# A change to a kernel

A Trainium2 kernel in Tile for eight cores. Each change is traced through the code before it is run; then its result is given, and at the end why.

## The inputs

From the reference program:

~~~python
D_MODEL = 1024
BATCH = 1
SEQ = 256
DEPTH = 2
D_FF = 2816
A_GROUPS = 4
A_GROUP_DIM = 128
A_WIDTH = A_GROUPS * A_GROUP_DIM
SGU_CHUNK = 128
B_HEADS = 8
HEAD_DIM = 64
B_WIDTH = B_HEADS * HEAD_DIM
MIX_WIDTH = A_WIDTH + B_WIDTH
IN_WIDTH = 2 * A_WIDTH + 3 * B_WIDTH
DILATED_BRANCHES = ((128, 1), (512, 4), (2048, 16))
HALF_STEPS = 64
ATT_BLOCK = 64
ROPE_THETA = 10000.0
POOL_WINDOWS = (2, 4, 8, 16)
POOL_GROUP_DIM = D_MODEL // len(POOL_WINDOWS)
N_EVEN = (DEPTH + 1) // 2
N_ODD = DEPTH // 2
RMS_EPS = 1e-6
NEG_BIG = -1e30
kernel_name = 'hybrid_sgu_dilated_pool_encoder'
_drawn_inputs = setup_float32
def setup_float32(seed: int = 0) -> dict:
    key = jax.random.key(0)
    ks = jax.random.split(key, 20)
    def nrm(k, shape, sc):
        return jax.random.normal(k, shape, jnp.float32) * sc
    def gain(k, shape):
        return 1.0 + 0.02 * jax.random.normal(k, shape, jnp.float32)
    return {
        'x': nrm(ks[0], (BATCH, SEQ, D_MODEL), 1.0),
        'ffn1_norm': gain(ks[1], (DEPTH, D_MODEL)),
        'ffn1_w_gate': nrm(ks[2], (DEPTH, D_MODEL, D_FF), D_MODEL ** -0.5),
        'ffn1_w_up': nrm(ks[3], (DEPTH, D_MODEL, D_FF), D_MODEL ** -0.5),
        'ffn1_w_down': nrm(ks[4], (DEPTH, D_FF, D_MODEL), D_FF ** -0.5),
        'mix_norm': gain(ks[5], (DEPTH, D_MODEL)),
        'even_w_in': nrm(ks[6], (N_EVEN, D_MODEL, IN_WIDTH), D_MODEL ** -0.5),
        'sgu_norm': gain(ks[7], (N_EVEN, A_GROUPS, A_GROUP_DIM)),
        'sgu_w_spatial': nrm(ks[8], (N_EVEN, A_GROUPS, SGU_CHUNK, SGU_CHUNK), SGU_CHUNK ** -0.5),
        'sgu_b_spatial': 1.0 + 0.1 * jax.random.normal(ks[9], (N_EVEN, A_GROUPS, SGU_CHUNK), jnp.float32),
        'attn_q_norm': gain(ks[10], (N_EVEN, HEAD_DIM)),
        'attn_k_norm': gain(ks[11], (N_EVEN, HEAD_DIM)),
        'even_w_out': nrm(ks[12], (N_EVEN, MIX_WIDTH, D_MODEL), MIX_WIDTH ** -0.5),
        'pool_w_group': nrm(ks[13], (N_ODD, len(POOL_WINDOWS), POOL_GROUP_DIM, POOL_GROUP_DIM), POOL_GROUP_DIM ** -0.5),
        'pool_scale': gain(ks[14], (N_ODD, D_MODEL)),
        'ffn2_norm': gain(ks[15], (DEPTH, D_MODEL)),
        'ffn2_w_gate': nrm(ks[16], (DEPTH, D_MODEL, D_FF), D_MODEL ** -0.5),
        'ffn2_w_up': nrm(ks[17], (DEPTH, D_MODEL, D_FF), D_MODEL ** -0.5),
        'ffn2_w_down': nrm(ks[18], (DEPTH, D_FF, D_MODEL), D_FF ** -0.5),
    }
def setup_float32(seed=0):
    import zlib
    import numpy as np
    out = dict(_drawn_inputs(seed))
    spreads = {}
    factors = {'ffn1_norm': 4.648,
     'mix_norm': 2.925,
     'sgu_norm': 7.097,
     'attn_q_norm': 8.0,
     'attn_k_norm': 8.0,
     'pool_scale': 5.034,
     'ffn2_norm': 6.144}
    for name, (base, spread) in spreads.items():
        noise = np.random.default_rng([zlib.crc32(name.encode()), seed]).standard_normal(out[name].shape)
        drawn = base * np.exp(spread * noise) if base else spread * noise
        out[name] = __import__('jax').numpy.asarray(drawn.astype(out[name].dtype))
    for name, factor in factors.items():
        out[name] = (out[name] * factor).astype(out[name].dtype)
    return out
def setup_inputs():
    return {k: jnp.asarray(v).astype(jnp.bfloat16) for k, v in setup_float32(0).items()}
~~~

## The kernel

This version passes the check below. Parts that the changes do not touch are left out, as marked.

~~~python
import math
import numpy as np
import ml_dtypes
import concourse.bass as bass
from concourse import mybir
BF = mybir.dt.bfloat16
F32 = mybir.dt.float32
ALU = mybir.AluOpType
ACTF = mybir.ActivationFunctionType
G = [list(range(8))]
SPLIT_R = {("f0", 1), ("m0", 0)}
ALL = ("core_a", "core_b", "hbm")
D = 1024
S = 256
FF = 352
EPS = 1e-6
WINDOWS = (2, 4, 8, 16)
TA = 120
TQ = 68
TB = 2 * TQ
MS = ((0, 128), (128, 128), (256, 96))
def input_shard_spec():
# ... lines 23 to 34 left out
def _attn_bias():
    i = np.arange(S)[:, None]
    j = np.arange(S)[None, :]
    c = np.zeros((S, S))
    for dil in (1, 4, 16):
        c += ((i - j) % dil == 0) & (np.abs(i - j) <= 64 * dil)
    b = np.where(c > 0, 8.0 * np.log(np.maximum(c, 1)), -1e30).astype(np.float32)
    return b.reshape(2, 128, S).transpose(1, 0, 2).copy()
def _rope():
    pos = np.arange(S, dtype=np.float32)
    inv = (10000.0 ** (-np.arange(0, 64, 2, dtype=np.float32) / 64)).astype(np.float32)
    ang = (pos[:, None] * inv[None, :]).astype(np.float32)
    ang = np.concatenate([ang, ang], -1)
    cos, sin = np.cos(ang), np.sin(ang)
    sin[:, :32] *= -1
    t = np.stack([cos, sin], 1).astype(np.float32)
    return t.reshape(2, 128, 2, 64).transpose(1, 0, 2, 3).copy()
def _pool_tables():
    T = np.zeros((4, S, S), np.float32)
    for g, win in enumerate(WINDOWS):
        lo = win // 2
        hi = win - 1 - lo
        for t in range(S):
            a, b = max(t - lo, 0), min(t + hi + 1, S)
            T[g, a:b, t] += 1.0 / (b - a)
            T[g, t, t] -= 1.0
    return T.astype(ml_dtypes.bfloat16)
def kernel(tc, ins, outs):
    nc = tc.nc
    out = outs[0]
    vec, act, pool, pe, sp = nc.vector, nc.scalar, nc.gpsimd, nc.tensor, nc.sync
    bias_t = nc.inline_tensor(_attn_bias(), name="attn_bias")
    rope_t = nc.inline_tensor(_rope(), name="rope_tab")
    pool_t = nc.inline_tensor(_pool_tables(), name="pool_tab")
    ident_t = nc.inline_tensor(np.eye(128, dtype=ml_dtypes.bfloat16), name="ident_bf")
    ET = mybir.EngineType
    with (
        tc.sbuf_pool(name="w", bufs=1) as wp,
        tc.sbuf_pool(name="x", bufs=1) as xp,
        tc.sbuf_pool(name="t", bufs=3) as tp,
        tc.psum_pool(name="pg", bufs=2) as pgu,
        tc.psum_pool(name="pd", bufs=1) as pdn,
        tc.psum_pool(name="pm", bufs=3) as pms,
        tc.psum_pool(name="pf", bufs=1) as pfl,
        tc.manual_schedule(engines={ET.PE, ET.DVE, ET.Activation, ET.Pool, ET.SP}),
    ):
        def W(shape, name, dt=BF):
            return wp.tile(shape, dt, name=name)
        def after(ins, *deps):
            for d in deps:
                tc.add_manual_dep(ins.ins, d.ins.name, mybir.DependencyInfo(mybir.DependencyClass.Sync, mybir.DependencyReason.DATA), reason="pace")
# ... lines 86 to 103 left out
        sp.dma_start(out=xtok[:, 0, :], in_=ins["x"][0, 0:128, :])
        act.dma_start(out=ident[:], in_=ident_t[:, :])
        act.dma_start(out=gr0[:], in_=ins["ffn1_norm"][0, :].rearrange("(k p) -> k p", p=128))
        def table(func):
            act.activation(dummy[:], neghalf[:], func)
# ... lines 109 to 165 left out
        chunk_i = iter(chunks)
        def release(n, dep):
            for j in range(n):
                c = next(chunk_i, None)
                if c is None:
                    return
                d = sp.dma_start(out=c[0], in_=c[1])
                if j == 0:
                    after(d, dep)
        agx, ssg, rcv = {}, {}, {}
        for st in ("f0", "m0", "f1", "f2", "m1", "f3"):
            for h in range(2):
                last = (st, h) == ("f3", 1)
                if st != "f0":
                    agx[st, h] = xp.tile([128, 8, TB if last else 128], BF, name=f"agx_{st}{h}")
                    ssg[st, h] = xp.tile([TQ, 8, 2] if last else [128, 8, 1], F32, name=f"ssg_{st}{h}")
                if st != "m1" and not last:
                    rcv[st, h] = xp.tile([128, 2, 8, 64] if (st, h) in SPLIT_R else [128, 8, 128], BF, name=f"rcv_{st}{h}")
        rcvl = [xp.tile([128, 8, TQ], BF, name=f"rcvl{q}") for q in range(2)]
        fin = [xp.tile([128, 8, 128], BF, name="fin0")] + [xp.tile([TQ, 8, 128], BF, name=f"fin1{q}") for q in range(2)]
        shared = [t[:] for t in (*agx.values(), *ssg.values(), *rcv.values(), *rcvl, *fin)]
        def xa(st, h, k):
            return agx[st, h][:, k, :]
        xl = xp.tile([128, TB], F32, name="xl")
        xres = [xp.tile([128, 128], F32, name="xres0")[:], xl[:, 128 - TA:]]
# ... lines 191 to 195 left out
        psw = pfl.tile([128, 512], F32, name="psf")
        for i in range(6):
            pe.matmul(psw[:], warm[:, 0:128], warm[:], start=True, stop=True)
        def rstd(ss_ap, n, name, cols=1):
            m = tp.tile([128, cols], F32, name=f"ms_{name}")
            if n == 1:
                vec.tensor_scalar(out=m[:], in0=ss_ap, scalar1=EPS, scalar2=None, op0=ALU.add)
            else:
                vec.tensor_scalar(out=m[:], in0=ss_ap, scalar1=1.0 / n, scalar2=EPS, op0=ALU.mult, op1=ALU.add)
            r = tp.tile([128, cols], F32, name=f"r_{name}")
            pool.tensor_tensor(out=r[:], in0=m[:], in1=neghalf[:].to_broadcast([128, cols]), op=ALU.pow)
            return m, r
        rts, mss = {}, {}
        def rt_step(st, h):
            m = tp.tile([128, 1], F32, name="ms_rtok")
            j = tp.tile([128, 8], F32, name="ssj")
            vec.tensor_tensor_reduce(out=j[:], in0=ssg[st, h][:, :, 0], in1=ones8[:], scale=1.0 / D, scalar=EPS, op0=ALU.mult, op1=ALU.add, accum_out=m[:])
            r = tp.tile([128, 1], F32, name="r_rtok")
            pool.tensor_tensor(out=r[:], in0=m[:], in1=neghalf[:], op=ALU.pow)
            mss[st, h], rts[st, h] = m, r
        psg = pms.tile([128, 8], BF, name="psm")
        pe.transpose(psg[:], gr0[:], ident[0:8, 0:8])
        vec.tensor_copy(out=gT0[:], in_=psg[:])
        vec.tensor_copy(out=identf[:], in_=ident[:])
        vec.tensor_scalar(out=ident2[:], in0=ident[:], scalar1=2.0, scalar2=None, op0=ALU.mult)
        x0 = [xp.tile([128, 8, 128], BF, name=f"x0{h}") for h in range(2)]
        def x_tr(h, psT):
            for k in range(8):
                pe.transpose(psT[k // 4][:, k % 4, :], xtok[:, h, k * 128:(k + 1) * 128], ident[:])
        def x_evac(h, psT):
# ... lines 226 to 230 left out
            junk = tp.tile([128, D], BF, name="junk")
            ss0 = tp.tile([128, 1], F32, name="ss0")
# ... lines 233 to 237 left out
        pA = [pms.tile([128, 4, 128], BF, name="psm") for _ in range(2)]
# ... lines 239 to 242 left out
        def rope_tables():
            for h in range(2):
                def r(c, a, b):
                    return rope[:, h, c, a:b].unsqueeze(1).to_broadcast([128, 2, b - a])
                pool.tensor_tensor(out=gc[:, h], in0=qkn[:], in1=r(0, 0, 64), op=ALU.mult)
                pool.tensor_tensor(out=gs[:, h, :, 0:32], in0=qkn[:, :, 32:64], in1=r(1, 0, 32), op=ALU.mult)
                pool.tensor_tensor(out=gs[:, h, :, 32:64], in0=qkn[:, :, 0:32], in1=r(1, 32, 64), op=ALU.mult)
        with tc.collective(replica_groups=G, shared_outs=shared, sems=56) as cc:
            sem_i = iter(cc.sems)
            def allgather(dst, src, pat):
                s = next(sem_i)
                inc = cc.remote_dma_broadcast_einops(dst, src, remote_sem=s, repeat=pat)
                cc.wait_inc(s, inc, acquire=[dst])
            def alltoall(dst, src):
                s = next(sem_i)
                inc = cc.remote_dma_broadcast_einops(dst, src, remote_sem=s, rearrange="R p S f -> S p R f")
                cc.wait_inc(s, inc, acquire=[dst])
            last_evac = [None]
            def evac(ps2, st, h, rel=0):
                snd = tp.tile([128, 8, 128], BF, name="snd")
                vec.tensor_copy(out=snd[:, 0:4, :], in_=ps2[0][:])
                i = act.copy(out=snd[:, 4:8, :], in_=ps2[1][:])
                alltoall(rcv[st, h][:], snd[:])
                last_evac[0] = i
                release(rel, i)
            def evac_split(ps2, st, h):
                for q in range(2):
                    t = slice(q * 64, q * 64 + 64)
                    snd = tp.tile([128, 8, 64], BF, name="snds")
                    vec.tensor_copy(out=snd[:, 0:4, :], in_=ps2[0][:, :, t])
                    last_evac[0] = act.copy(out=snd[:, 4:8, :], in_=ps2[1][:, :, t])
                    alltoall(rcv[st, h][:, q], snd[:])
            class Tail:
                def __init__(self, st, nst, h, half, rel):
                    self.a = (st, nst, h, half, rel)
                def red1(self):
                    st, nst, h, half, rel = self.a
                    self.ps = pms.tile([128, 128], F32, name="psm")
                    pe.matmul(self.ps[:], (ident2 if half else identf)[:], xres[h], start=True, stop=False)
                def red2(self):
                    st, nst, h, half, rel = self.a
                    for r in range(8):
                        pe.matmul(self.ps[:], ident[:], rcv[st, h][:, r, :], start=False, stop=(r == 7))
                def red(self):
                    self.red1()
                    self.red2()
                def sx(self, send=True):
                    st, nst, h, half, rel = self.a
                    c = gcol[nst]
                    sx = tp.tile([128, 128], BF, name="sx")
                    i = vec.tensor_scalar(out=sx[:], in0=self.ps[:], scalar1=(gTh if half else gT)[:, c:c + 1], scalar2=None, op0=ALU.mult)
                    self.sxt, self.sxi = sx, i
                    if send:
                        self.send()
                def send(self):
                    st, nst, h, half, rel = self.a
                    allgather(agx[nst, h][:], self.sxt[:], "R p f -> S p R f")
                    release(rel[0], self.sxi)
                def xr(self):
                    st, nst, h, half, rel = self.a
                    vec.tensor_scalar(out=xres[h], in0=self.ps[:], scalar1=0.5 if half else 1.0, scalar2=None, op0=ALU.mult)
                def sq(self, src=None):
                    st, nst, h, half, rel = self.a
                    self.sqt = tp.tile([128, 128], BF, name="sq")
                    if src is None:
                        act.activation(self.sqt[:], self.ps[:], ACTF.Square, scale=0.5 if half else 1.0)
                    else:
                        act.activation(self.sqt[:], src, ACTF.Square)
                def t1(self):
                    self.red()
                    self.sx()
                    self.sq()
                    self.xr()
                def t1s(self):
                    self.red()
                    self.sq()
                    self.sx(False)
                    self.xr()
                def pre(self):
                    h, c = self.a[2], gcol[self.a[1]]
                    self.xg = tp.tile([128, 128], F32, name="xg")
                    pool.tensor_scalar(out=self.xg[:], in0=xres[h], scalar1=gT[:, c:c + 1], scalar2=None, op0=ALU.mult)
                def ta(self):
                    st, nst, h, half, rel = self.a
                    c = gcol[nst]
                    self.ps = pms.tile([128, 128], F32, name="psm")
                    for r in range(8):
                        pe.matmul(self.ps[:], ident[:], rcv[st, h][:, r, :], start=(r == 0), stop=(r == 7))
                    sx = tp.tile([128, 128], BF, name="sx")
                    i = vec.scalar_tensor_tensor(out=sx[:], in0=self.ps[:], scalar=(gTh if half else gT)[:, c:c + 1], in1=self.xg[:], op0=ALU.mult, op1=ALU.add)
                    allgather(agx[nst, h][:], sx[:], "R p f -> S p R f")
                    release(rel[0], i)
                def tb(self):
                    st, nst, h, half, rel = self.a
                    vec.scalar_tensor_tensor(out=xres[h], in0=self.ps[:], scalar=0.5 if half else 1.0, in1=xres[h], op0=ALU.mult, op1=ALU.add)
                def tc(self):
                    self.sq(xres[self.a[2]])
                def t2(self):
                    st, nst, h, half, rel = self.a
                    ps = pms.tile([128, 1], F32, name="psm")
                    pe.matmul(ps[:], self.sqt[:], ones_bf[:, 0:1], start=True, stop=True)
                    s1 = tp.tile([128, 1], F32, name="s1")
                    i = act.copy(out=s1[:], in_=ps[:])
                    allgather(ssg[nst, h][:], s1[:], "R p f -> S p R f")
                    release(rel[1], i)
            class TailS(Tail):
                def red1(self):
                    st, nst, h, half, rel = self.a
                    self.ps = [pms.tile([128, 64], F32, name="psm") for _ in range(2)]
                    self.sxt = tp.tile([128, 128], BF, name="sx")
                    self.sqt = tp.tile([128, 128], BF, name="sq")
                    for q in range(2):
                        pe.matmul(self.ps[q][:], (ident2 if half else identf)[:], xres[h][:, q * 64:q * 64 + 64], start=True, stop=False)
                def red2(self):
                    st, nst, h, half, rel = self.a
                    for q in range(2):
                        for r in range(8):
                            pe.matmul(self.ps[q][:], ident[:], rcv[st, h][:, q, r, :], start=False, stop=(r == 7))
                def sx(self, send=True):
                    st, nst, h, half, rel = self.a
                    c = gcol[nst]
                    for q in range(2):
                        self.sxi = vec.tensor_scalar(out=self.sxt[:, q * 64:q * 64 + 64], in0=self.ps[q][:], scalar1=(gTh if half else gT)[:, c:c + 1], scalar2=None, op0=ALU.mult)
                        if send:
                            self.sendq(q)
                def sendq(self, q):
                    st, nst, h, half, rel = self.a
                    allgather(agx[nst, h][:, :, q * 64:q * 64 + 64], self.sxt[:, q * 64:q * 64 + 64], "R p f -> S p R f")
                def send(self):
                    self.sendq(0)
                    self.sendq(1)
                def sq(self):
                    st, nst, h, half, rel = self.a
                    for q in range(2):
                        act.activation(self.sqt[:, q * 64:q * 64 + 64], self.ps[q][:], ACTF.Square, scale=0.5 if half else 1.0)
                def xr(self):
                    st, nst, h, half, rel = self.a
                    for q in range(2):
                        vec.tensor_scalar(out=xres[h][:, q * 64:q * 64 + 64], in0=self.ps[q][:], scalar1=0.5 if half else 1.0, scalar2=None, op0=ALU.mult)
            def fill(n, w=512):
                ps = pfl.tile([128, 512], F32, name="psf")
                for _ in range(n):
                    pe.matmul(ps[:, 0:w], warm[:, 0:128], warm[:, 0:w], start=True, stop=True)
            class Glu:
                def __init__(self, rt, hT):
                    self.rt, self.hT, self.h = rt, hT, {}
                def mul(self, m, gate, up):
                    pm = MS[m][1]
                    sg = tp.tile([128, 128], F32, name="sg")
                    act.activation(sg[:, :pm], gate, ACTF.Silu, scale=self.rt[:])
                    hh = tp.tile([128, 128], BF, name="hh")
                    self.i = vec.scalar_tensor_tensor(out=hh[:, :pm], in0=up, scalar=self.rt[:], in1=sg[:, :pm], op0=ALU.mult, op1=ALU.mult)
                    self.h[m] = hh
                def tr(self, m, eng):
                    pm = MS[m][1]
                    ps = pms.tile([128, 128], BF, name="psm")
                    pe.transpose(ps[:pm, :], self.h[m][:, :pm], ident[:])
                    (vec.tensor_copy if eng is vec else act.copy)(out=self.hT[:pm, m, :], in_=ps[:pm, :])
            class Down:
                def __init__(self, wd, hT, last, ps=None):
                    self.wd, self.hT, self.last = wd, hT, last
                    self.ps = ps or [pdn.tile([128, 4, 128], F32, name=f"psd{i}") for i in range(2)]
                def k(self, k, i, js=range(4)):
                    pm = MS[k][1]
                    if self.last:
                        pe.matmul(self.ps[i][:].rearrange("p a b -> p (a b)"), self.hT[:pm, k, :], self.wd[:pm, k, i * 512:(i + 1) * 512], start=(k == 0), stop=(k == 2))
                    else:
                        for j in js:
                            c = (4 * i + j) * 128
                            pe.matmul(self.ps[i][:, j, :], self.wd[:pm, k, c:c + 128], self.hT[:pm, k, :], start=(k == 0 and j == 0), stop=(k == 2), skip_group_check=True)
            def ffn_half(st, i, h, hooks, rel, last=False, late=False):
                wgu, wd = ffw[i][:2]
                hT = tp.tile([128, 3, 128], BF, name="hT")
                def hook(n):
                    for f in hooks.get(n, ()):
                        f()
                g = None
                for m, (mo, pm) in enumerate(MS):
                    if m == 2:
                        gp, up = pgu.tile([128, 128], F32, name="psgu"), pfl.tile([128, 128], F32, name="psf")
                        for q, ps in ((0, gp), (1, up)):
                            for k in range(8):
                                pe.matmul(ps[:, :pm], xa(st, h, k), wgu[:, k, q, mo:mo + pm], start=(k == 0), stop=(k == 7))
                                if q == 0:
                                    hook((m, k))
                            if q == 0:
                                hook("g2")
                                if not late:
                                    g.tr(1, vec)
                        gate, up = gp[:, :pm], up[:, :pm]
                    else:
                        ps = pgu.tile([128, 2, 128], F32, name="psgu")
                        for k in range(8):
                            pe.matmul(ps[:, :, :pm], xa(st, h, k), wgu[:, k, :, mo:mo + pm], start=(k == 0), stop=(k == 7))
                            hook((m, k))
                            if k == 3 and m == 0:
                                if (st, h) not in rts:
                                    rt_step(st, h)
                                g = Glu(rts[st, h], hT)
                        gate, up = ps[:, 0, :pm], ps[:, 1, :pm]
                    if m == 1:
                        g.tr(0, vec)
                    g.mul(m, gate, up)
                hook("m2")
                d = Down(wd, hT, last)
                d.k(0, 0)
                if late:
                    g.tr(1, vec)
                d.k(0, 1)
                hook("d00")
                if not late:
                    d.k(1, 0)
                hook("d0")
                g.tr(2, vec)
                if late:
                    d.k(1, 0)
                d.k(1, 1)
                hook("d1")
                d.k(2, 0)
                d.k(2, 1)
                hook("d2")
                if (st, h) in SPLIT_R:
                    evac_split(d.ps, st, h)
                else:
                    evac(d.ps, st, h, rel)
                hook("post")
            pB = [pdn.tile([128, 4, 128], BF, name=f"psd{i}") for i in range(2)]
            x_tr(1, pB)
            x_evac(1, pB)
            wgu, wd = ffw[0][:2]
            pf = [[pgu.tile([128, FF], F32, name="psgu") for _ in range(2)], [pms.tile([128, FF], F32, name="psm"), pfl.tile([128, FF], F32, name="psf")]]
            def f0_gu(h, c, ks=(0, 1)):
                for k in (2 * c + e for e in ks):
                    for q in range(2):
                        pe.matmul(pf[h][q][:], x0[h][:, k, :], wgu[:, k, q, :], start=(k == 0), stop=(k == 7))
            gl = [Glu(rts["f0", h], tp.tile([128, 3, 128], BF, name="hT")) for h in range(2)]
            def f0_mul(h, m):
                mo, pm = MS[m]
                gl[h].mul(m, pf[h][0][:, mo:mo + pm], pf[h][1][:, mo:mo + pm])
            f0_gu(0, 0)
            f0_gu(0, 1)
            f0_gu(1, 0)
            px = pdn.tile([128, 264], BF, name="psd0")
# ... lines 486 to 505 left out
            f0_mul(1, 1)
            dA = Down(wd, gl[0].hT, False)
            dA.k(0, 0)
            dA.k(0, 1)
            f0_mul(1, 2)
            table(ACTF.Gelu)
            dA.k(1, 0)
            dA.k(1, 1)
# ... lines 514 to 517 left out
            gl[1].tr(2, vec)
            evac(dA.ps, "f0", 0)
            dB = Down(wd, gl[1].hT, False, [pgu.tile([128, 4, 128], F32, name="psgu") for _ in range(2)])
            for k in range(3):
                dB.k(k, 0)
                dB.k(k, 1)
            evac_split(dB.ps, "f0", 1)
            rope_tables()
            tA, tB = Tail("f0", "m0", 0, True, (0, 0)), TailS("f0", "m0", 1, True, (0, 14))
            qT = [xp.tile([64, 128], F32, name=f"qT{h}") for h in range(2)]
            kT = [xp.tile([64, 128], F32, name=f"kT{h}") for h in range(2)]
            vv = [xp.tile([128, 64], BF, name=f"vv{h}") for h in range(2)]
            fr = [{"ab": xp.tile([128, 128], BF, name=f"ab{h}")} for h in range(2)]
            def m0_qkv(h):
                psz = pgu.tile([128, 128], F32, name="psgu")
                for k in range(8):
                    pe.matmul(psz[:], xa("m0", h, k), wz[:, k, 256:384], start=(k == 0), stop=(k == 7))
                ssq = tp.tile([128, 2], F32, name="ssq")
                fr[h].update(psz=psz, ssq=ssq)
            def m0_uv(h, ks=range(8)):
                if "psu" not in fr[h]:
                    fr[h]["psu"] = pdn.tile([128, 256], F32, name=f"psd{h}")
                for k in ks:
                    pe.matmul(fr[h]["psu"][:], xa("m0", h, k), wz[:, k, 0:256], start=(k == 0), stop=(k == 7))
            def m0_cp(h):
                qk = tp.tile([128, 2, 64], F32, name="qk")
                act.copy(out=qk[:], in_=fr[h]["psz"][:].rearrange("p (a b) -> p a b", a=2))
                fr[h]["qk"] = qk
            def m0_rope(h):
                qk, ssq = fr[h]["qk"], fr[h]["ssq"]
                ra = tp.tile([128, 2, 64], F32, name="ra")
                rbb = tp.tile([128, 2, 64], F32, name="rbb")
                sqs = tp.tile([128, 2, 64], F32, name="sqs")
# ... lines 551 to 553 left out
                mq = tp.tile([128, 2], F32, name="mq")
                vec.scalar_tensor_tensor(out=mq[:], in0=mss["m0", h][:].to_broadcast([128, 2]), scalar=EPS, in1=ssq[:], op0=ALU.mult, op1=ALU.add)
                rq = tp.tile([128, 2], F32, name="rq")
# ... lines 557 to 563 left out
            def m0_qk(h):
                ra, rq = fr[h]["ra"], fr[h]["rq"]
                qkb = tp.tile([128, 2, 64], F32, name="qkb")
                vec.tensor_tensor(out=qkb[:], in0=ra[:], in1=rq[:].unsqueeze(2).to_broadcast([128, 2, 64]), op=ALU.mult)
                fr[h]["qkb"] = qkb
            def m0_qkT(h):
                for j, dst in ((1, kT), (0, qT)):
                    pst = pms.tile([64, 128], F32, name="psm")
                    pe.transpose(pst[:], fr[h]["qkb"][:, j, :], identf[:])
                    (vec.tensor_copy if h else act.copy)(out=dst[h][:], in_=pst[:])
            def m0_gv(h):
                ug = tp.tile([128, 192], F32, name="ug")
                act.activation(ug[:], fr[h]["psu"][:, 0:192], ACTF.Gelu, scale=rts["m0", h][:])
                fr[h]["ug"] = ug
            def m0_vv(h):
                act.activation(vv[h][:], fr[h]["psu"][:, 192:256], ACTF.Copy, scale=rts["m0", h][:])
            def m0_sgu1(h):
                ug = fr[h]["ug"]
                gsq = tp.tile([128, 128], F32, name="gsq")
                ssv = tp.tile([128, 1], F32, name="ssv")
                vec.scalar_tensor_tensor(out=gsq[:], in0=ug[:, 64:192], scalar=1.0 / 128, in1=ug[:, 64:192], op0=ALU.mult, op1=ALU.mult, accum_out=ssv[:])
                _, fr[h]["rg"] = rstd(ssv[:], 1, "rg")
                ugs = tp.tile([128, 64], F32, name="ugs")
                pool.tensor_tensor(out=ugs[:], in0=ug[:, 64:128], in1=sgn[:], op=ALU.mult)
                fr[h]["ugs"] = ugs
            def m0_sgu2(h):
                gvn = tp.tile([128, 64], BF, name="gvn")
                act.activation(gvn[:], fr[h]["ugs"][:], ACTF.Copy, scale=fr[h]["rg"][:])
                psx = pms.tile([128, 64], F32, name="psm")
                pe.matmul(psx[:], wspT[:], gvn[:], start=True, stop=True)
                fr[h]["psx"] = psx
            def m0_sgu3(h):
                mx = tp.tile([128, 64], F32, name="mx")
                act.activation(mx[:], fr[h]["psx"][:], ACTF.Identity, bias=gT[:, 6:7])
                pool.tensor_tensor(out=fr[h]["ab"][:, 0:64], in0=mx[:], in1=fr[h]["ug"][:, 0:64], op=ALU.mult)
            def m0_mm(h, j):
                if "pss" not in fr[h]:
                    fr[h]["pss"] = pgu.tile([128, S], F32, name="psgu")
                pe.matmul(fr[h]["pss"][:, j * 128:(j + 1) * 128], qT[h][:], kT[j][:], start=True, stop=True, skip_group_check=True)
            def m0_score(h):
                pss = fr[h]["pss"]
                sm = tp.tile([128, S], F32, name="sm")
                nm = tp.tile([128, 1], F32, name="nm")
                vec.tensor_tensor_reduce(out=sm[:], in0=pss[:], in1=abias[:, h, :], scale=-0.125, scalar=3e38, op0=ALU.add, op1=ALU.min, accum_out=nm[:])
                den = tp.tile([128, 1], F32, name="den")
                p = tp.tile([128, S], BF, name="p")
                act.activation(p[:], sm[:], ACTF.Exp, bias=nm[:], scale=-1.0, accum_out=den[:])
                fr[h].update(p=p, den=den)
            def m0_pT(h):
                rd = tp.tile([128, 1], F32, name="rd")
                vec.reciprocal(rd[:], fr[h]["den"][:])
                pT = tp.tile([128, 2, 128], BF, name="pT")
                pst = pms.tile([128, 2, 128], BF, name="psm")
                for j in range(2):
                    pe.transpose(pst[:, j, :], fr[h]["p"][:, j * 128:(j + 1) * 128], ident[:])
                vec.tensor_copy(out=pT[:], in_=pst[:])
                fr[h].update(pT=pT, rd=rd)
            def m0_o(h):
                pso = pms.tile([128, 64], F32, name="psm")
                for j in range(2):
                    pe.matmul(pso[:], fr[h]["pT"][:, j, :], vv[j][:], start=(j == 0), stop=(j == 1))
                vec.tensor_scalar(out=fr[h]["ab"][:, 64:128], in0=pso[:], scalar1=fr[h]["rd"][:], scalar2=None, op0=ALU.mult)
            def m0_abT(h):
                psa = pms.tile([128, 128], BF, name="psm")
                pe.transpose(psa[:], fr[h]["ab"][:], ident[:])
                abT = tp.tile([128, 128], BF, name="abT")
                vec.tensor_copy(out=abT[:], in_=psa[:])
                fr[h]["abT"] = abT
            def m0_out(h, send=True):
                ps2 = [pdn.tile([128, 4, 128], F32, name=f"psd{i}") for i in range(2)]
                for j in range(8):
                    pe.matmul(ps2[j // 4][:, j % 4, :], wo[:, j * 128:(j + 1) * 128], fr[h]["abT"][:], start=True, stop=True)
                if send:
                    (evac if h else evac_split)(ps2, "m0", h)
                return ps2
            tA.red1()
            tB.red1()
            tA.red2()
            tA.sx()
            tA.sq()
            tB.red2()
            fill(2)
            tB.sx()
            tA.xr()
            tA.t2()
            tB.sq()
            tB.xr()
            tB.t2()
            wspT = W([128, 128], "wspT")
            psw = pms.tile([128, 128], BF, name="psm")
            pe.transpose(psw[:], wsp[:], ident[:])
            act.copy(out=wspT[:], in_=psw[:])
            m0_qkv(0)
            rt_step("m0", 0)
            rt_step("m0", 1)
            m0_cp(0)
            m0_rope(0)
# ... lines 661 to 670 left out
            m0_qkT(0)
            table(ACTF.Exp)
            fill(3)
            m0_sgu1(0)
            m0_qk(1)
# ... lines 676 to 680 left out
            m0_mm(1, 1)
            fill(1)
            m0_sgu2(0)
            m0_score(0)
            m0_sgu3(0)
            m0_score(1)
            fill(1)
            m0_pT(0)
            fill(1)
            m0_o(0)
            m0_pT(1)
            m0_sgu2(1)
            m0_sgu3(1)
            fill(1)
            m0_abT(0)
            fill(1)
            m0_out(0)
            table(ACTF.Silu)
            tA, tB = TailS("m0", "f1", 0, False, (0, 4)), Tail("m0", "f1", 1, False, (3, 0))
            tA.red1()
            m0_o(1)
            fill(1)
            m0_abT(1)
            fill(2)
            tA.red2()
            tA.sx()
            tA.sq()
            tA.xr()
            ps2 = m0_out(1, False)
            tA.t2()
            evac(ps2, "m0", 1)
            fill(1)
            ffn_half("f1", 1, 0, {(0, 3): [tB.pre], (1, 7): [tB.ta], "g2": [tB.tb], "m2": [tB.tc], "d0": [tB.t2], "post": [lambda: rt_step("f1", 1)]}, 4, late=True)
            tA = Tail("f1", "f2", 0, True, (1, 0))
            ffn_half("f1", 1, 1, {(0, 3): [tA.pre], (2, 1): [tA.ta], "g2": [tA.tb], "m2": [tA.tc], "d0": [tA.t2], "post": [lambda: rt_step("f2", 0)]}, 4)
            tB = Tail("f1", "f2", 1, True, (1, 0))
            ffn_half("f2", 2, 0, {(0, 3): [tB.pre], (2, 1): [tB.ta], "g2": [tB.tb], "m2": [tB.tc], "d0": [tB.t2], "post": [lambda: rt_step("f2", 1)]}, 4)
            tA, tB = Tail("f2", "m1", 0, True, (0, 1)), Tail("f2", "m1", 1, True, (0, 0))
            pgi = pidp // 2 * 2
            zs = [xp.tile([128, 128], BF, name=f"zs{h}") for h in range(2)]
            psz = {}
            xg = [xp.tile([128, 128], F32, name="xgm0"), xp.tile([128, TB], F32, name="xgm1")]
            gg = W([128, 1], "gg", F32)
            vec.tensor_tensor(out=gg[:], in0=gT[:, 5:6], in1=gT[:, 3:4], op=ALU.mult)
            def m1_z(h):
                psz[h] = pms.tile([128, 128], F32, name="psm")
                for k in range(2):
                    pe.matmul(psz[h][:], agx["m1", h][:, bass.ds(pgi + k, 1), :].rearrange("p o f -> p (o f)"), wpl[:, k, :], start=(k == 0), stop=(k == 1))
            def m1_zs(h):
                if ("m1", h) not in rts:
                    rt_step("m1", h)
                vec.tensor_scalar(out=zs[h][:], in0=psz[h][:], scalar1=rts["m1", h][:], scalar2=None, op0=ALU.mult)
            def m1_xg(h):
                pool.tensor_scalar(out=xg[h][:], in0=xl[:] if h else xres[0], scalar1=gT[:, 3:4], scalar2=None, op0=ALU.mult)
            def m1_edge():
                pool.tensor_copy(out=xl[:, 0:128 - TA], in_=xres[0][:, TA:128])
            m1 = {}
            def m1_pool(h):
                n = TB if h else 128
                ps = pms.tile([128, n], F32, name="psm")
                for j in range(h + 1):
                    pe.matmul(ps[:], zs[j][:], ptab[:, j, TA:S] if h else ptab[:, j, 0:128], start=(j == 0), stop=(j == h))
                sx = tp.tile([128, n], BF, name="sxm")
                vec.scalar_tensor_tensor(out=sx[:], in0=ps[:], scalar=gg[:], in1=xg[h][:], op0=ALU.mult, op1=ALU.add)
                allgather(agx["f3", h][:], sx[:], "R p f -> S p R f")
                m1[h] = ps
            def m1_xr(h):
                x = xl[:] if h else xres[0]
                vec.scalar_tensor_tensor(out=x, in0=m1[h][:], scalar=gT[:, 5:6], in1=x, op0=ALU.mult, op1=ALU.add)
                sq = tp.tile([128, TB if h else 128], BF, name="sqm")
                act.activation(sq[:], x, ACTF.Square)
                m1["sq", h] = sq
            def m1_ss(h):
                if h:
                    ps = pms.tile([TQ, 2], F32, name="psm")
                    for q in range(2):
                        pe.matmul(ps[:, q:q + 1], m1["sq", h][:, q * TQ:q * TQ + TQ], ones_bf[:, 0:1], start=True, stop=True, skip_group_check=True)
                    s1 = tp.tile([TQ, 2], F32, name="s1l")
                else:
                    ps = pms.tile([128, 1], F32, name="psm")
                    pe.matmul(ps[:], m1["sq", h][:], ones_bf[:, 0:1], start=True, stop=True)
                    s1 = tp.tile([128, 1], F32, name="s1")
                i = act.copy(out=s1[:], in_=ps[:])
                allgather(ssg["f3", h][:], s1[:], "R p f -> S p R f")
                if h == 0:
                    release(1, i)
            rb = xp.tile([128, TB], F32, name="rb")
            def f3_rb():
                m = tp.tile([TQ, 2], F32, name="ms_l")
                vec.tensor_reduce(out=m[:], in_=ssg["f3", 1][:].rearrange("p r q -> p q r"), op=ALU.add, axis=mybir.AxisListType.X)
                vec.tensor_scalar(out=m[:], in0=m[:], scalar1=1.0 / D, scalar2=EPS, op0=ALU.mult, op1=ALU.add)
                r = tp.tile([TQ, 2], F32, name="r_l")
                pool.tensor_tensor(out=r[:], in0=m[:], in1=neghalf[0:TQ].to_broadcast([TQ, 2]), op=ALU.pow)
                dg = tp.tile([TQ, 2, TQ], F32, name="dg")
                vec.tensor_tensor(out=dg[:], in0=identf[0:TQ, 0:TQ].unsqueeze(1).to_broadcast([TQ, 2, TQ]), in1=r[:].unsqueeze(2).to_broadcast([TQ, 2, TQ]), op=ALU.mult)
                ps = pms.tile([128, TB], F32, name="psm")
                pe.matmul(ps[:], onesf[:], dg[:].rearrange("p q t -> p (q t)"), start=True, stop=True)
                act.copy(out=rb[:], in_=ps[:])
            ffn_half("f2", 2, 1, {(0, 3): [tA.pre, tB.pre], (2, 1): [tA.ta], "g2": [tA.tb], "m2": [tA.tc, m1_edge, lambda: m1_xg(0)], "d00": [tA.t2], "d2": [lambda: m1_z(0), lambda: rt_step("m1", 0)]}, 1)
            fill(4)
            m1_zs(0)
            m1_pool(0)
            m1_xr(0)
            fill(4)
            m1_ss(0)
            tB.ta()
            tB.tb()
            tB.tc()
            xt = {}
            def f3_xt(h):
                ps = pms.tile([128, 128], F32, name="psm")
                pe.transpose(ps[:], xres[h], identf[:])
                xt[h] = xp.tile([128, 128], F32, name=f"xt{h}")
                vec.tensor_copy(out=xt[h][:], in_=ps[:])
            fos = []
            def final0():
                ps = pms.tile([128, 128], F32, name="psm")
                fo = tp.tile([128, 128], BF, name="fo")
                for r in range(8):
                    pe.matmul(ps[:], ident[:], rcv["f3", 0][:, r, :], start=(r == 0), stop=(r == 7))
                vec.scalar_tensor_tensor(out=fo[:], in0=ps[:], scalar=0.5, in1=xt[0][:], op0=ALU.mult, op1=ALU.add)
                allgather(fin[0][:], fo[:], "R p f -> S p R f")
            def final1():
                pss = [pms.tile([TQ, 128], F32, name="psm") for _ in range(2)]
                for q in range(2):
                    pe.matmul(pss[q][:], xl[:, q * TQ:q * TQ + TQ], ident2[:], start=True, stop=False)
                fill(3)
                for q in range(2):
                    fo = tp.tile([TQ, 128], BF, name="fol")
                    for r in range(8):
                        pe.matmul(pss[q][:], rcvl[q][:, r, :], ident[:], start=False, stop=(r == 7))
                    fos.append(vec.tensor_scalar(out=fo[:], in0=pss[q][:], scalar1=0.5, scalar2=None, op0=ALU.mult))
                    allgather(fin[1 + q][:], fo[:], "R p f -> S p R f")
            def store(lo, n, t, dep=None):
                d = sp.dma_start(out=out[0, lo:lo + n, :], in_=t[0:n].rearrange("p r f -> p (r f)"))
                if dep:
                    after(d, dep)
            def f3_second(hooks):
                wgu, wd = ffw[3][:2]
                hT = xp.tile([128, 3, TB], BF, name="hTl")
                def hook(n):
                    for f in hooks.get(n, ()):
                        f()
                rbb = rb[:].unsqueeze(1).to_broadcast([128, 2, TB])
                for m, (mo, pm) in enumerate(MS):
                    sg = tp.tile([128, TB], F32, name="sgl")
                    gu = tp.tile([128, 2, TB], F32, name="gul")
                    if m == 2:
                        gp, up = pgu.tile([128, TB], F32, name="psgu"), pms.tile([128, TB], F32, name="psm")
                        for q, ps in ((0, gp), (1, up)):
                            for k in range(8):
                                pe.matmul(ps[:pm, :], wgu[:, k, q, mo:mo + pm], agx["f3", 1][:, k, :], start=(k == 0), stop=(k == 7))
                            if q == 0:
                                hook((m, 0))
                        vec.tensor_tensor(out=gu[:pm, 0], in0=gp[:pm], in1=rb[:pm], op=ALU.mult)
                        act.activation(sg[:pm], gu[:pm, 0], ACTF.Silu)
                        vec.tensor_tensor(out=sg[:pm], in0=sg[:pm], in1=rb[:pm], op=ALU.mult)
                        vec.tensor_tensor(out=hT[:pm, m, :], in0=up[:pm], in1=sg[:pm], op=ALU.mult)
                        continue
                    ps = pgu.tile([128, 2, TB], F32, name="psgu")
                    for k in range(8):
                        for q in range(2):
                            pe.matmul(ps[:pm, q, :], wgu[:, k, q, mo:mo + pm], agx["f3", 1][:, k, :], start=(k == 0 and q == 0), stop=(k == 7), skip_group_check=True)
                        hook((m, k))
                    vec.tensor_tensor(out=gu[:pm], in0=ps[:pm], in1=rbb[:pm], op=ALU.mult)
                    act.activation(sg[:pm], gu[:pm, 0], ACTF.Silu)
                    vec.tensor_tensor(out=hT[:pm, m, :], in0=gu[:pm, 1], in1=sg[:pm], op=ALU.mult)
                b = [pdn.tile([128, 3, TB], F32, name="psd0"), pdn.tile([128, 3, TB], F32, name="psd1"), pfl.tile([128, 2, TB], F32, name="psf")]
                for k, (_, pm) in enumerate(MS):
                    for j in range(8):
                        pe.matmul(b[j // 3][:, j % 3, :], wd[:pm, k, j * 128:j * 128 + 128], hT[:pm, k, :], start=(k == 0 and j % 3 == 0), stop=(k == 2), skip_group_check=True)
                    hook(k)
                for q in range(2):
                    t = slice(q * TQ, q * TQ + TQ)
                    snd = tp.tile([128, 8, TQ], BF, name="sndl")
                    vec.tensor_copy(out=snd[:, 0:3, :], in_=b[0][:, :, t])
                    act.copy(out=snd[:, 3:6, :], in_=b[1][:, :, t])
                    vec.tensor_copy(out=snd[:, 6:8, :], in_=b[2][:, :, t])
                    alltoall(rcvl[q][:], snd[:])
            ffn_half("f3", 3, 0, {(0, 5): [tB.t2, lambda: m1_xg(1)], (1, 1): [lambda: f3_xt(0)], (1, 6): [lambda: m1_z(1), lambda: rt_step("m1", 1)],
                                  (2, 0): [lambda: m1_zs(1)], "d0": [lambda: m1_pool(1), lambda: m1_xr(1)], "d2": [lambda: m1_ss(1)]}, 0, last=True, late=True)
            f3_second({(0, 7): [f3_rb], (2, 0): [final0]})
            final1()
            store(0, TA, fin[0], fos[1])
            for q in range(2):
# ... lines 866 to 868 left out
~~~

## The check

Each version is built for the chip and then run in the instruction-level simulator with its race detector on. The run must end, and the outputs must be finite and agree with the reference within bounds. A version can fail by a data race, a semaphore race, a deadlock, NaN or inf, wrong values, a read of memory that it has not written, or a refusal by the build. The simulator fills memory that was never written with NaN and refuses most reads of bytes that still belong to an earlier tile. Tile gives a tile its slot at its first write; tiles of one tag take their slots in the order in which the code first writes them, while other ready work may be reordered; a deadlock over slots is found when the kernel is built.

## Change 1, to the kernel above

~~~diff
--- before.py
+++ after.py
@@ -8,7 +8,7 @@
 ALU = mybir.AluOpType
 ACTF = mybir.ActivationFunctionType
 G = [list(range(8))]
-SPLIT_R = {("f0", 1), ("m0", 0)}
+SPLIT_R = {("f0", 1), ("m0", 0), ("f2", 1)}
 ALL = ("core_a", "core_b", "hbm")
 D = 1024
 S = 256
@@ -425,7 +425,9 @@
                                 pe.matmul(ps[:, :pm], xa(st, h, k), wgu[:, k, q, mo:mo + pm], start=(k == 0), stop=(k == 7))
                                 if q == 0:
                                     hook((m, k))
-                            if q == 0:
+                            if q:
+                                hook("u2")
+                            else:
                                 hook("g2")
                                 if not late:
                                     g.tr(1, vec)
@@ -715,7 +717,7 @@
             ffn_half("f1", 1, 1, {(0, 3): [tA.pre], (2, 1): [tA.ta], "g2": [tA.tb], "m2": [tA.tc], "d0": [tA.t2], "post": [lambda: rt_step("f2", 0)]}, 4)
             tB = Tail("f1", "f2", 1, True, (1, 0))
             ffn_half("f2", 2, 0, {(0, 3): [tB.pre], (2, 1): [tB.ta], "g2": [tB.tb], "m2": [tB.tc], "d0": [tB.t2], "post": [lambda: rt_step("f2", 1)]}, 4)
-            tA, tB = Tail("f2", "m1", 0, True, (0, 1)), Tail("f2", "m1", 1, True, (0, 0))
+            tA, tB = Tail("f2", "m1", 0, True, (0, 1)), TailS("f2", "m1", 1, True, (0, 1))
             pgi = pidp // 2 * 2
             zs = [xp.tile([128, 128], BF, name=f"zs{h}") for h in range(2)]
             psz = {}
@@ -741,9 +743,11 @@
                 for j in range(h + 1):
                     pe.matmul(ps[:], zs[j][:], ptab[:, j, TA:S] if h else ptab[:, j, 0:128], start=(j == 0), stop=(j == h))
                 sx = tp.tile([128, n], BF, name="sxm")
-                vec.scalar_tensor_tensor(out=sx[:], in0=ps[:], scalar=gg[:], in1=xg[h][:], op0=ALU.mult, op1=ALU.add)
+                i = vec.scalar_tensor_tensor(out=sx[:], in0=ps[:], scalar=gg[:], in1=xg[h][:], op0=ALU.mult, op1=ALU.add)
                 allgather(agx["f3", h][:], sx[:], "R p f -> S p R f")
                 m1[h] = ps
+                if h == 0:
+                    release(1, i)
             def m1_xr(h):
                 x = xl[:] if h else xres[0]
                 vec.scalar_tensor_tensor(out=x, in0=m1[h][:], scalar=gT[:, 5:6], in1=x, op0=ALU.mult, op1=ALU.add)
@@ -760,10 +764,8 @@
                     ps = pms.tile([128, 1], F32, name="psm")
                     pe.matmul(ps[:], m1["sq", h][:], ones_bf[:, 0:1], start=True, stop=True)
                     s1 = tp.tile([128, 1], F32, name="s1")
-                i = act.copy(out=s1[:], in_=ps[:])
+                act.copy(out=s1[:], in_=ps[:])
                 allgather(ssg["f3", h][:], s1[:], "R p f -> S p R f")
-                if h == 0:
-                    release(1, i)
             rb = xp.tile([128, TB], F32, name="rb")
             def f3_rb():
                 m = tp.tile([TQ, 2], F32, name="ms_l")
@@ -773,19 +775,24 @@
                 pool.tensor_tensor(out=r[:], in0=m[:], in1=neghalf[0:TQ].to_broadcast([TQ, 2]), op=ALU.pow)
                 dg = tp.tile([TQ, 2, TQ], F32, name="dg")
                 vec.tensor_tensor(out=dg[:], in0=identf[0:TQ, 0:TQ].unsqueeze(1).to_broadcast([TQ, 2, TQ]), in1=r[:].unsqueeze(2).to_broadcast([TQ, 2, TQ]), op=ALU.mult)
+                m1["dg"] = dg
+            def f3_rb2():
+                dg = m1["dg"]
                 ps = pms.tile([128, TB], F32, name="psm")
                 pe.matmul(ps[:], onesf[:], dg[:].rearrange("p q t -> p (q t)"), start=True, stop=True)
                 act.copy(out=rb[:], in_=ps[:])
-            ffn_half("f2", 2, 1, {(0, 3): [tA.pre, tB.pre], (2, 1): [tA.ta], "g2": [tA.tb], "m2": [tA.tc, m1_edge, lambda: m1_xg(0)], "d00": [tA.t2], "d2": [lambda: m1_z(0), lambda: rt_step("m1", 0)]}, 1)
-            fill(4)
+            ffn_half("f2", 2, 1, {(0, 3): [tA.pre], (2, 1): [tA.ta], "g2": [tA.tb], "m2": [tA.tc, m1_edge, lambda: m1_xg(0)], "d00": [tA.t2], "d2": [lambda: m1_z(0), lambda: rt_step("m1", 0)]}, 0)
+            fill(3)
             m1_zs(0)
             m1_pool(0)
             m1_xr(0)
-            fill(4)
+            tB.red1()
+            fill(2)
             m1_ss(0)
-            tB.ta()
-            tB.tb()
-            tB.tc()
+            tB.red2()
+            tB.sq()
+            tB.sx()
+            tB.xr()
             xt = {}
             def f3_xt(h):
                 ps = pms.tile([128, 128], F32, name="psm")
@@ -804,7 +811,7 @@
                 pss = [pms.tile([TQ, 128], F32, name="psm") for _ in range(2)]
                 for q in range(2):
                     pe.matmul(pss[q][:], xl[:, q * TQ:q * TQ + TQ], ident2[:], start=True, stop=False)
-                fill(3)
+                fill(5)
                 for q in range(2):
                     fo = tp.tile([TQ, 128], BF, name="fol")
                     for r in range(8):
@@ -822,29 +829,36 @@
                     for f in hooks.get(n, ()):
                         f()
                 rbb = rb[:].unsqueeze(1).to_broadcast([128, 2, TB])
-                for m, (mo, pm) in enumerate(MS):
-                    sg = tp.tile([128, TB], F32, name="sgl")
-                    gu = tp.tile([128, 2, TB], F32, name="gul")
-                    if m == 2:
-                        gp, up = pgu.tile([128, TB], F32, name="psgu"), pms.tile([128, TB], F32, name="psm")
-                        for q, ps in ((0, gp), (1, up)):
-                            for k in range(8):
-                                pe.matmul(ps[:pm, :], wgu[:, k, q, mo:mo + pm], agx["f3", 1][:, k, :], start=(k == 0), stop=(k == 7))
-                            if q == 0:
-                                hook((m, 0))
-                        vec.tensor_tensor(out=gu[:pm, 0], in0=gp[:pm], in1=rb[:pm], op=ALU.mult)
-                        act.activation(sg[:pm], gu[:pm, 0], ACTF.Silu)
-                        vec.tensor_tensor(out=sg[:pm], in0=sg[:pm], in1=rb[:pm], op=ALU.mult)
-                        vec.tensor_tensor(out=hT[:pm, m, :], in0=up[:pm], in1=sg[:pm], op=ALU.mult)
-                        continue
+                pss = []
+                for m, (mo, pm) in enumerate(MS[:2]):
                     ps = pgu.tile([128, 2, TB], F32, name="psgu")
+                    pss.append(ps)
                     for k in range(8):
                         for q in range(2):
                             pe.matmul(ps[:pm, q, :], wgu[:, k, q, mo:mo + pm], agx["f3", 1][:, k, :], start=(k == 0 and q == 0), stop=(k == 7), skip_group_check=True)
                         hook((m, k))
-                    vec.tensor_tensor(out=gu[:pm], in0=ps[:pm], in1=rbb[:pm], op=ALU.mult)
-                    act.activation(sg[:pm], gu[:pm, 0], ACTF.Silu)
-                    vec.tensor_tensor(out=hT[:pm, m, :], in0=gu[:pm, 1], in1=sg[:pm], op=ALU.mult)
+                gus, sgs = [], []
+                for ps in pss:
+                    sg = tp.tile([128, TB], F32, name="sgl")
+                    gu = tp.tile([128, 2, TB], F32, name="gul")
+                    vec.tensor_tensor(out=gu[:], in0=ps[:], in1=rbb, op=ALU.mult)
+                    act.activation(sg[:], gu[:, 0], ACTF.Silu)
+                    gus.append(gu)
+                    sgs.append(sg)
+                mo, pm = MS[2]
+                gp, up = (pms.tile([128, TB], F32, name="psm") for _ in range(2))
+                for q, ps in ((0, gp), (1, up)):
+                    for k in range(8):
+                        pe.matmul(ps[:pm, :], wgu[:, k, q, mo:mo + pm], agx["f3", 1][:, k, :], start=(k == 0), stop=(k == 7))
+                        hook((2 + q, k))
+                sg = tp.tile([128, TB], F32, name="sgl")
+                gu = tp.tile([128, TB], F32, name="gul2")
+                vec.tensor_tensor(out=gu[:pm], in0=gp[:pm], in1=rb[:pm], op=ALU.mult)
+                act.activation(sg[:pm], gu[:pm], ACTF.Silu)
+                for m in range(2):
+                    vec.tensor_tensor(out=hT[:, m, :], in0=gus[m][:, 1], in1=sgs[m][:], op=ALU.mult)
+                vec.tensor_tensor(out=sg[:pm], in0=sg[:pm], in1=rb[:pm], op=ALU.mult)
+                vec.tensor_tensor(out=hT[:pm, 2, :], in0=up[:pm], in1=sg[:pm], op=ALU.mult)
                 b = [pdn.tile([128, 3, TB], F32, name="psd0"), pdn.tile([128, 3, TB], F32, name="psd1"), pfl.tile([128, 2, TB], F32, name="psf")]
                 for k, (_, pm) in enumerate(MS):
                     for j in range(8):
@@ -855,11 +869,11 @@
                     snd = tp.tile([128, 8, TQ], BF, name="sndl")
                     vec.tensor_copy(out=snd[:, 0:3, :], in_=b[0][:, :, t])
                     act.copy(out=snd[:, 3:6, :], in_=b[1][:, :, t])
-                    vec.tensor_copy(out=snd[:, 6:8, :], in_=b[2][:, :, t])
+                    (act.copy if q else vec.tensor_copy)(out=snd[:, 6:8, :], in_=b[2][:, :, t])
                     alltoall(rcvl[q][:], snd[:])
-            ffn_half("f3", 3, 0, {(0, 5): [tB.t2, lambda: m1_xg(1)], (1, 1): [lambda: f3_xt(0)], (1, 6): [lambda: m1_z(1), lambda: rt_step("m1", 1)],
-                                  (2, 0): [lambda: m1_zs(1)], "d0": [lambda: m1_pool(1), lambda: m1_xr(1)], "d2": [lambda: m1_ss(1)]}, 0, last=True, late=True)
-            f3_second({(0, 7): [f3_rb], (2, 0): [final0]})
+            ffn_half("f3", 3, 0, {(0, 2): [tB.t2, lambda: m1_xg(1)], (1, 4): [lambda: m1_z(1), lambda: rt_step("m1", 1)], (1, 7): [lambda: m1_zs(1)],
+                                  "u2": [lambda: m1_pool(1)], "d0": [lambda: m1_xr(1)], "d1": [lambda: m1_ss(1)], "d2": [lambda: f3_xt(0)]}, 0, last=True, late=True)
+            f3_second({(0, 7): [f3_rb], (1, 3): [f3_rb2], (3, 7): [final0]})
             final1()
             store(0, TA, fin[0], fos[1])
             for q in range(2):
~~~

### Trace

1. Hunks in order.
 - `SPLIT_R` gains `("f2", 1)`: `rcv["f2",1]` becomes [128,2,8,64], and `evac_split` is taken for that half.
 - `ffn_half` gains a hook key `"u2"` after the up loop of m=2.
 - `tB` for f2→m1 becomes `TailS`, rel (0,1): two psm tiles, two half allgathers.
 - `m1_pool(0)` takes over the `release(1, i)` from `m1_ss(0)`.
 - `f3_rb` is cut in two; `m1["dg"]` carries the tile to `f3_rb2`.
 - The f2 half-1 call drops `tB.pre` and sets rel to 0. Then `tB.red1`, `m1_ss(0)`, `red2`, `sq`, `sx`, `xr`.
 - `fill(5)` in `final1`.
 - `f3_second`: two psgu tiles first, scaled afterwards; m=2 in two psm tiles; new tag `gul2`.
 - Last send: `act.copy` for q=1.
 - f3 hook positions move.

2. Split shapes. `evac_split` runs q=0,1 with `snd` [128,8,64] into `rcv[st, h][:, q]`, also [128,8,64]. The only reader of `rcv["f2",1]` is `tB.red2`, which indexes `[:, q, r, :]`, r=0..7: 64 columns against `self.ps[q]` [128,64]. The plain `red2` and `ta` index form would be wrong here, but `tB.ta()` is removed. Shapes agree.

3. Arithmetic of the new tail. half=True, so `red1` puts `ident2`·x = 2x in PSUM and `red2` adds the sum s. `sx` multiplies by `gTh`, which in the old `ta` scaled s next to `xg` = gT·x; with gTh half of gT the result is gT·x + gTh·s, equal to the old one. `sq` uses scale 0.5 and `xr` writes 0.5(2x+s) = x+0.5s, as `tb` did. Nothing still reads `tB.xg`. Values are kept.

4. Semaphores. Printed uses before: alltoall 1+2+2+1+2+2+1+2 = 13; agx gathers 1+2+2+1+2+2+2 = 12; ssg 10; fin 3; total 38. The change adds one alltoall and one allgather: 40 of `sems=56`. Each transfer takes its own semaphore through `next(sem_i)`, so no wait can be met by another transfer's count.

5. Does `m1_z(1)` wait for both halves of `agx["m1",1]`? Each `sendq(q)` has `cc.wait_inc(s, inc, acquire=[dst])` on columns 0..63 and 64..127. The read `agx["m1", h][:, bass.ds(pgi + k, 1), :]` takes all 128 columns of a runtime row, so it meets both destinations, each of which covers all 8 rows. Both sends are traced at `tB.sx()`, before hook (1,4). Ordered.

6. psm slots, 3 banks, f2 half 1 onward. `tr(0)`, `ta`, `tr(1)`, `t2`, `tr(2)`, `psz[0]`, then `m1_pool(0)`. At `red1` two tiles open; with m1[0] that makes three, needing `tr(2)` and `psz[0]` free. `tr(2)` is copied by ACT or DVE in the half; `psz[0]` is read by `m1_zs(0)`, earlier on DVE. Next `m1_ss(0)` needs a fourth: m1[0] is last read by the DVE op in `m1_xr(0)`, which precedes and needs no later PE work. No cycle. `red2` only continues the two open tiles.

7. Open accumulation across `fill(2)` and `m1_ss(0)`: the Trainium skill's PSUM page says a start matmul clears the written bits of its own 2 KiB bank. `ps[0]`, `ps[1]`, the psf tile and the `m1_ss` tile are separate tiles and so separate banks. The sums survive.

8. psm in f3 half 0: `t2` at (0,2), `psz[1]` at (1,4), `tr(0)`, `m1_pool(1)` at u2, `tr(1)`, `tr(2)`, `m1_ss(1)` at d1, `f3_xt(0)` at d2. Could `m1_pool(1)` held to d0 starve `tr(2)`? Live then: m1[1] and at most `tr(1)`; `m1_xr(1)` also comes before `tr(2)`. Could `tr(1)` starve? It needs the slot of `psz[1]`, read at (1,7). Closed.

9. psm in f3_second: `f3_rb2` at (1,3), gp, up, then `final0` at (3,7). The three before it fill all banks; `final0` needs the rb tile, read by `act.copy(out=rb[:]...)`, issued before the Silu calls. `final0`'s DVE op precedes the gp reads on DVE, but waits only on PE sums and `rcv["f3",0]`, sent by every core before f3_second. `final1` takes two slots freed by `final0`'s DVE op and the gp read. No cycle.

10. psgu, 2 banks: the two `pss` tiles follow f3's m=1 tile and gp, read in `mul(1)` and `mul(2)`. No third psgu tile follows. `sgl`: two in `sgs` plus one, three of bufs=3; `gul`: two. `gul2` adds 3×544 bytes, small growth.

11. Who writes before each read? `rb` is written at (1,3), read after both loops. `m1["dg"]` is set at (0,7), read at (1,3). `xt[0]` is set at d2, read at (3,7), and `xres[0]` has had `m1_xr(0)` since long before. `xl[:, 0:8]` comes from `m1_edge` ahead of `m1_xr(0)` on the traced order, `xl[:, 8:]` from `tB.xr()`; `m1_xg(1)` at (0,2) follows both. `zs[1]` is set at (1,7), read at u2. `xg[1]` set at (0,2), read at u2. `m1["sq",1]` set at d0, read at d1. All written first.

12. Hook keys: int keys `hook(k)` do not meet tuples; (3,7) is reached with q=1, k=7. `"u2"` runs with every other half giving `()`. `f3_rb` waits for `ssg["f3",1]`, sent at d1.

13. New operands: ACT copies PSUM fp32 to bf16 SBUF, legal. DVE products `gus[m][:, 1]`×`sgs[m]` are SBUF from partition 0; `up[:pm]` is the single PSUM input of its op. Legal.

14. Weight chunks. Releases were 1 (tA.t2), 1 (evac), 1 (`m1_ss(0)`); now 1 (tA.t2), 1 (`m1_pool(0)`), 1 (tB.t2 at f3's (0,2)). Does the last chunk hold weights that PE reads before (0,2)? That would be a read ahead of its write. `ffn_chunks` is left out, and the chunk is the last of the printed count; a down weight would be read only after m=2. This place stays open, with no printed line against it.

15. Other engines' order: Pool's `m1_xg(1)` now stands before the f3 `rt_step` pow and waits for `tB.xr`, which needs `red2` and so only `rcv["f2",1]`, sent before. `s1` uses: tA.t2, `m1_ss(0)`, tB.t2, three of bufs=3. `fill(5)` waits for `b[2]`, whose q=1 reader is now ACT; that copy needs no later PE work.

16. Weighing: no certain fault found. The riskiest new access is `m1_z(1)` over two half gathers, closed by the two `wait_inc` acquires covering all columns; the remaining doubt is the last chunk's late release. The forecast is that the version passes.

Verdict before the run: it passes the check (chance of passing: 80 in 100).

### Result

The version passed the check.

## Why change 1 passed

A near version read memory that it had not written, or went out of bounds:

~~~text
concourse.bass_interp.WorkerFailure: Worker process crashed during simulation: 2 (exit code 1), 4 (exit code 1), 6 (exit code 1)
Worker 2 raised RuntimeError: Attempt to read data for sbuf tensor rb_1208 (id: 229) accessed memory that's uninitialized
(The other workers' errors are in this exception's `raised`, and on stderr.)
~~~

From that version to this one:

~~~diff
--- before.py
+++ after.py
@@ -776,4 +776,7 @@
                 dg = tp.tile([TQ, 2, TQ], F32, name="dg")
                 vec.tensor_tensor(out=dg[:], in0=identf[0:TQ, 0:TQ].unsqueeze(1).to_broadcast([TQ, 2, TQ]), in1=r[:].unsqueeze(2).to_broadcast([TQ, 2, TQ]), op=ALU.mult)
+                m1["dg"] = dg
+            def f3_rb2():
+                dg = m1["dg"]
                 ps = pms.tile([128, TB], F32, name="psm")
                 pe.matmul(ps[:], onesf[:], dg[:].rearrange("p q t -> p (q t)"), start=True, stop=True)
@@ -827,27 +830,34 @@
                         f()
                 rbb = rb[:].unsqueeze(1).to_broadcast([128, 2, TB])
-                for m, (mo, pm) in enumerate(MS):
-                    sg = tp.tile([128, TB], F32, name="sgl")
-                    gu = tp.tile([128, 2, TB], F32, name="gul")
-                    if m == 2:
-                        gp, up = (pms.tile([128, TB], F32, name="psm") for _ in range(2))
-                        for q, ps in ((0, gp), (1, up)):
-                            for k in range(8):
-                                pe.matmul(ps[:pm, :], wgu[:, k, q, mo:mo + pm], agx["f3", 1][:, k, :], start=(k == 0), stop=(k == 7))
-                            if q == 0:
-                                hook((m, 0))
-                        vec.tensor_tensor(out=gu[:pm, 0], in0=gp[:pm], in1=rb[:pm], op=ALU.mult)
-                        act.activation(sg[:pm], gu[:pm, 0], ACTF.Silu)
-                        vec.tensor_tensor(out=sg[:pm], in0=sg[:pm], in1=rb[:pm], op=ALU.mult)
-                        vec.tensor_tensor(out=hT[:pm, m, :], in0=up[:pm], in1=sg[:pm], op=ALU.mult)
-                        continue
+                pss = []
+                for m, (mo, pm) in enumerate(MS[:2]):
                     ps = pgu.tile([128, 2, TB], F32, name="psgu")
+                    pss.append(ps)
                     for k in range(8):
                         for q in range(2):
                             pe.matmul(ps[:pm, q, :], wgu[:, k, q, mo:mo + pm], agx["f3", 1][:, k, :], start=(k == 0 and q == 0), stop=(k == 7), skip_group_check=True)
                         hook((m, k))
-                    vec.tensor_tensor(out=gu[:pm], in0=ps[:pm], in1=rbb[:pm], op=ALU.mult)
-                    act.activation(sg[:pm], gu[:pm, 0], ACTF.Silu)
-                    vec.tensor_tensor(out=hT[:pm, m, :], in0=gu[:pm, 1], in1=sg[:pm], op=ALU.mult)
+                gus, sgs = [], []
+                for ps in pss:
+                    sg = tp.tile([128, TB], F32, name="sgl")
+                    gu = tp.tile([128, 2, TB], F32, name="gul")
+                    vec.tensor_tensor(out=gu[:], in0=ps[:], in1=rbb, op=ALU.mult)
+                    act.activation(sg[:], gu[:, 0], ACTF.Silu)
+                    gus.append(gu)
+                    sgs.append(sg)
+                mo, pm = MS[2]
+                gp, up = (pms.tile([128, TB], F32, name="psm") for _ in range(2))
+                for q, ps in ((0, gp), (1, up)):
+                    for k in range(8):
+                        pe.matmul(ps[:pm, :], wgu[:, k, q, mo:mo + pm], agx["f3", 1][:, k, :], start=(k == 0), stop=(k == 7))
+                        hook((2 + q, k))
+                sg = tp.tile([128, TB], F32, name="sgl")
+                gu = tp.tile([128, TB], F32, name="gul2")
+                vec.tensor_tensor(out=gu[:pm], in0=gp[:pm], in1=rb[:pm], op=ALU.mult)
+                act.activation(sg[:pm], gu[:pm], ACTF.Silu)
+                for m in range(2):
+                    vec.tensor_tensor(out=hT[:, m, :], in0=gus[m][:, 1], in1=sgs[m][:], op=ALU.mult)
+                vec.tensor_tensor(out=sg[:pm], in0=sg[:pm], in1=rb[:pm], op=ALU.mult)
+                vec.tensor_tensor(out=hT[:pm, 2, :], in0=up[:pm], in1=sg[:pm], op=ALU.mult)
                 b = [pdn.tile([128, 3, TB], F32, name="psd0"), pdn.tile([128, 3, TB], F32, name="psd1"), pfl.tile([128, 2, TB], F32, name="psf")]
                 for k, (_, pm) in enumerate(MS):
@@ -864,5 +874,5 @@
             ffn_half("f3", 3, 0, {(0, 2): [tB.t2, lambda: m1_xg(1)], (1, 4): [lambda: m1_z(1), lambda: rt_step("m1", 1)], (1, 7): [lambda: m1_zs(1)],
                                   "u2": [lambda: m1_pool(1)], "d0": [lambda: m1_xr(1)], "d1": [lambda: m1_ss(1)], "d2": [lambda: f3_xt(0)]}, 0, last=True, late=True)
-            f3_second({(1, 2): [f3_rb], (2, 0): [final0]})
+            f3_second({(0, 7): [f3_rb], (1, 3): [f3_rb2], (3, 7): [final0]})
             final1()
             store(0, TA, fin[0], fos[1])
~~~

The near version broke at `rb`, the scale table of `f3_second`. Its only writer is `act.copy(out=rb[:], in_=ps[:])`. In the near version that copy stood inside `f3_rb`, hooked at `(1, 2)`. Its loop issued `vec.tensor_tensor(out=gu[:pm], in0=ps[:pm], in1=rbb[:pm], op=ALU.mult)` at the end of m=0, before m=1 had begun. That read was therefore traced ahead of the only write. Tile orders a read after writes already traced, so here it could only hold the later write back. The message names the tile, `rb_1208`, and calls its memory uninitialized; the reading instruction is not named, but m=0's product is the first read in program order.

In the passing version the m=0 and m=1 loops only fill the two psgu tiles in `pss`. `f3_rb` runs at `(0, 7)` and `f3_rb2`, with the copy, at `(1, 3)`; the line `for ps in pss:` with its `in1=rbb` comes after both loops. The m=2 reads of `rb[:pm]` come later still. Moving the hook alone to `(1, 3)` would not have been enough with the old loop. The starting kernel was safe because `f3_rb` ran whole at `(0, 7)`, ahead of m=0's product. Holding both products back needs two psgu tiles live, and that tag has two slots.

On a chip. No chip run of this version is shown, and a pass in the simulator leaves that open.

The trace in hindsight. The forecast was right. Step 11 decided it: `rb` "is written at (1,3), read after both loops", which is exactly what the near version lacked. Step 10 supports it: both `pss` tiles fit the two psgu slots. Step 16 ranked `m1_z(1)` as the riskiest access, while the near run points at `rb`; step 11 had closed that already.



The recounts hold: 13 alltoalls, 12 + 10 + 3 gathers, 38 in all, then 40; three chunk releases, in the stretch that step 14 counts, before and after. Step 3 rested on the unprinted definition of `gTh`, and step 14 left open the last chunk, since the lines that fill `chunks` are left out. The pass settles both for the simulator only.

To carry over. When a producer is issued from a hook inside a loop, compare the hook's trip with the first trip whose body reads the tile: a tile's first write traced after its first read leaves that read on unwritten memory.
